# A change to a kernel

A Trainium2 kernel in raw Bass. Each change is traced through the code before it is run; then its result is given, and at the end why.

## The inputs

From the reference program:

~~~python
D_MODEL = 1024
BATCH = 1
SEQ = 256
DEPTH = 2
SSD_HEADS = 16
SSD_HEAD_DIM = 64
SSD_WIDTH = SSD_HEADS * SSD_HEAD_DIM
SSD_GROUPS = 4
SSD_STATE = 128
CONV_K = 4
SSD_CHUNK = 128
CONV_DIM = SSD_WIDTH + 2 * SSD_GROUPS * SSD_STATE
ATT_HEADS = 16
ATT_HEAD_DIM = 64
ATT_WIDTH = ATT_HEADS * ATT_HEAD_DIM
ATT_BRANCHES = ((128, 1), (512, 4), (2048, 16))
BAND_BLOCK = 128
MIX_WIDTH = SSD_WIDTH + ATT_WIDTH
IN_PROJ = SSD_WIDTH + CONV_DIM + SSD_HEADS + 3 * ATT_WIDTH
D_FF = 2816
EPS = 1e-6
DEPTH_2 = 1
CONV_DIM_2 = 512
CONV_WIDTH = 31
GLA_HEADS = 4
GLA_DK = 128
GLA_DV = 256
GLA_LOWRANK = 16
GLA_TAU = 16.0
GLA_CHUNK = 64
QK_DIM = GLA_HEADS * GLA_DK
V_DIM = GLA_HEADS * GLA_DV
N_BRANCH = 2
N_GROUPS = 4
EXPERTS_PER_GROUP = 8
N_EXPERTS = N_GROUPS * EXPERTS_PER_GROUP
TOP_K = 2
D_EXPERT = 512
N_MOD = 6
IN_SIZES = (2 * CONV_DIM_2, QK_DIM, QK_DIM, V_DIM, V_DIM, GLA_LOWRANK, N_BRANCH * D_MODEL)
_drawn_inputs = setup_inputs
def setup_inputs(seed=0):
    out = dict(first_inputs(seed))
    for name, value in second_inputs(seed + 1).items():
        if name != "x":
            out[name + "_2"] = value
    return out
def setup_inputs(seed=0):
    import zlib
    import numpy as np
    out = dict(_drawn_inputs(seed))
    spreads = {}
    factors = {'ffn1_norm': 3.5,
     'd_skip': 5.963,
     'ssd_norm': 3.205,
     'q_norm': 8.0,
     'k_norm': 8.0,
     'ffn2_norm': 5.293,
     'b_ada_2': 4.612,
     'g_norm1_2': 6.376,
     'b_dw_2': 64.0,
     'g_conv_ln_2': 64.0,
     'b_conv_ln_2': 200.0,
     'b_conv_pw_2': 157.92,
     'w_a2_2': 3.524,
     'b_a2_2': 34.582,
     'g_gla_norm_2': 8.0,
     'g_norm2_2': 5.044,
     'b_router_g_2': 22.965,
     'b_router_e_2': 80.078}
    for name, (base, spread) in spreads.items():
        noise = np.random.default_rng([zlib.crc32(name.encode()), seed]).standard_normal(out[name].shape)
        drawn = base * np.exp(spread * noise) if base else spread * noise
        out[name] = __import__('jax').numpy.asarray(drawn.astype(out[name].dtype))
    for name, factor in factors.items():
        out[name] = (out[name] * factor).astype(out[name].dtype)
    return out
~~~

## The kernel

This version passes the check below. Parts that the changes do not touch are left out, as marked.

~~~python
import itertools
from contextlib import ExitStack
import concourse.bass as bass
from concourse import mybir
import numpy as np
F32 = mybir.dt.float32
F32R = mybir.dt.float32r
U32 = mybir.dt.uint32
ALU = mybir.AluOpType
ACT = mybir.ActivationFunctionType
AX_X = mybir.AxisListType.X
P = 128
SEQ = 256
NT = SEQ // P
D = 1024
KD = D // P
DEPTH = 2
# ... lines 18 to 41 left out
GH = 4
# ... lines 43 to 48 left out
N_GROUPS = 4
PER_GROUP = 8
EXPERTS = N_GROUPS * PER_GROUP
D_EXPERT = 512
CPE = D_EXPERT // P
CAP = 64
LEVELS = (64, 32, 16, 8, 4, 2, 1)
PIECES = 8
SH1, SC1, GA1, SH2, SC2, GA2, SHF, SCF = range(PIECES)
B_ADA, B_C, B_N1, B_N2, B_NF, B_PW, B_GLA, B_DW, B_LG, B_LB, B_A2 = 0, 64, 72, 80, 88, 96, 104, 112, 116, 120, 124
N_COLC = CONV_W * NC2
K_ID, K_TRI, K_NEG, K_CNT, K_IOTA = 0, 128, 256, 640, 1024
N_CONST = 1088
def constants():
# ... lines 63 to 69 left out
    iota = np.broadcast_to(np.arange(CAP) + 1.0, (P, CAP))
# ... lines 71 to 97 left out
def two_blocks(nc, d, out):
# ... lines 99 to 113 left out
    U1 = 3 * DEPTH
    A1 = 4 * DEPTH
# ... lines 116 to 127 left out
    FILL, RING, ROWD = Order(fills), Order(slots), Order(rows_d)
    AF = attention_fills()
    ctx = ExitStack()
    with ctx:
        def sb(name, shape, dt=F32):
            return ctx.enter_context(nc.sbuf_tensor(name, shape, dt))
        def sem(name):
            return ctx.enter_context(nc.semaphore(name))
        with nc.sbuf_tensor("ring", [P, SLOTS, SLOT], F32) as ring, \
                nc.sbuf_tensor("ring_d", [P, SLOTS, SLOT_D], F32) as ring_d, \
                nc.sbuf_tensor("arena", [P, ARENA], F32) as arena:
# ... lines 139 to 173 left out
        xnT = sb("xnT", [P, KD, SEQ])
        konst = sb("konst", [P, N_CONST])
        ones = sb("ones", [P, P])
# ... lines 177 to 183 left out
        wr = sb("wr", [P, KD, N_GROUPS + EXPERTS])
# ... lines 185 to 201 left out
        stat = sb("stat", [P, 64])
        ss, std, rstd, half_rstd = stat[:, 0:2], stat[:, 2:4], stat[:, 4:6], stat[:, 6:8]
        gate_s = part([2, SEQ])
        hid = part([2, SEQ])
        xsc = part([NT, D])
# ... lines 207 to 209 left out
        after = at[0]
# ... lines 211 to 216 left out
        after = at[0]
# ... lines 218 to 255 left out
        graw = part([GH, SEQ])
        bcum = part([GH, SEQ])
# ... lines 258 to 273 left out
        rg = graw
        rgs = bcum
# ... lines 276 to 279 left out
        merged_h, merged_l = in_rT, in_v2
        def w2_high_home(b):
            if b % 3 < 2:
                a = ring_d_low[:, 2 * (b % 3):2 * (b % 3) + 2, :].rearrange("p a b -> p (a b)")
# ... lines 284 to 290 stand in the diff
        y2 = part([NT, D])
        rowf = part([3, D])
        assert at[0] <= ARENA, at[0]
        at[0] = A_X + 2 * KD * SEQ
# ... lines 295 to 299 left out
        EP = EXPERTS + 2
        comb, place = route(EP), route(EP)
# ... lines 302 to 305 left out
        sel = part([NT, 2 * CAP])
# ... lines 307 to 310 left out
        out_e = part([D])
        selw = part([NT, 2 * CAP])
        selT = part([SEQ])
# ... lines 314 to 326 left out
        acc = ctx.enter_context(nc.psum_tensor("acc", [P, NT, D], F32))
        misc = ctx.enter_context(nc.psum_tensor("misc", [P, 4, 512], F32))
        ident = konst[:, K_ID:K_ID + P]
# ... lines 330 to 340 left out
        filled = sem("filled")
        drained = [sem(f"drained{b}") for b in range(4)]
        acc_free = sem("acc_free")
        acc_half = sem("acc_half")
        x_ready = sem("x_ready")
# ... lines 346 to 396 left out
        merged_ready = sem("merged_ready")
# ... lines 398 to 400 left out
        w2_high = sem("w2_high")
        w2_low = sem("w2_low")
        pc_read = sem("pc_read")
# ... lines 404 to 410 stand in the diff
        y_final = sem("y_final")
        mask_ready = sem("mask_ready")
        flag_ready = sem("flag_ready")
        sel_ready = sem("sel_ready")
# ... lines 415 to 429 left out
        dve_step = sem("dve_step")
# ... lines 431 to 434 left out
        def wait_filled(eng, m):
            eng.wait_ge(filled, fill_count(m))
# ... lines 437 to 439 left out
        def wait_drained(eng, m0, i=0, j=0):
            m = m0 + j
            eng.wait_ge(drained[m % 4], i + (m // 4 + 1))
# ... lines 443 to 498 left out
        def wait_pair_filled(eng, i, k):
            eng.wait_ge(filled, i * FILLS + (FILLED0 + k))
# ... lines 501 to 511 left out
        def by_part(a):
            return a.rearrange("p (q k) -> p k q", k=KD)
        def token(t):
            return u2[:, t, :].rearrange("p (k q) -> p k q", k=KD)
        block = ctx.enter_context(nc.Block())
        @block.sync
        def _(sp):
# ... lines 519 to 529 left out
            def load_down(n0, i, j, down, row):
                claim_d(n0, i, j)
                s = (n0 + j) % SLOTS
                sp.dma_start(ring_d[:, s, :], down[bass.ds(row, P), :]).then_inc(loaded_d[s], LOAD)
# ... lines 534 to 614 left out
        def _(pe):
# ... lines 616 to 619 left out
            def claim_bank(m0, i=0, j=0):
                m = m0 + j
                if m >= 4 or not isinstance(i, int):
                    pe.wait_ge(drained[m % 4], i + m // 4)
                return bank_of(m)
# ... lines 625 to 627 left out
            def turn(m0, src, groups):
                for q in groups:
                    b = claim_bank(m0 + q)
                    for kk in range(2):
                        for t in range(NT):
                            k = 2 * q + kk
                            mm = pe.transpose(b[:, kk * SEQ + t * P:kk * SEQ + (t + 1) * P],
                                              src[:, t, k * P:(k + 1) * P], ident)
                    mm.then_inc(filled, 1)
            def turn_rows(u):
                for q in range(4):
                    if not u:
                        for t in range(NT):
                            pe.wait_ge(x_in[t], 16)
                    else:
                        pe.wait_ge(x_ready, 2 * (u - 1) + q // 2 + 1)
                    turn(FILL["norm", u], x, [q])
# ... lines 645 to 650 left out
            def norm(u):
# ... lines 652 to 655 left out
            def gate_up(m0, n0, i, c, u=None):
                b = claim_bank(m0, i, c)
                for g in range(2):
# ... lines 659 to 661 left out
                    cs = slice(c % 2 * P, (c % 2 + 1) * P)
# ... lines 663 to 668 left out
            def down(m0, n0, d0, g0, i, c, start, stop):
# ... lines 670 to 676 left out
                for t, cc in quarters:
                    ts = slice(t * P, (t + 1) * P)
                    cs = slice(cc * 512, (cc + 1) * 512)
# ... lines 680 to 711 left out
            def cols_split(m, j):
# ... lines 713 to 719 left out
                for c in range(2):
                    cs = slice(c * P, (c + 1) * P)
# ... lines 722 to 744 left out
            def ssd_and_projections(l, a):
# ... lines 746 to 752 left out
                for j in range(8 - X_SPLIT, 8):
# ... lines 754 to 756 left out
                    for c in range(2):
                        cs = slice(c * P, (c + 1) * P)
# ... lines 759 to 833 left out
                for q in range(2):
# ... lines 835 to 839 left out
                    mm.then_inc(filled, 1)
                project(l, FILL["v", l, 3], 15)
            def attention_and_out(l, a):
                m0 = FILL["att", l]
                n0 = RING["wout", l]
                def scores(h):
# ... lines 846 to 849 left out
                    pe.matmul(b[:, P:3 * P], q[:, P:SEQ], k, start=True, stop=True).then_inc(filled, 1)
                def turn_weights(h):
# ... lines 852 to 855 left out
                    mm.then_inc(filled, 1)
# ... lines 857 to 888 left out
                for h in range(HEADS + 3):
# ... lines 890 to 897 left out
                    if h == 0:
                        pe.wait_ge(acc_free, a)
# ... lines 900 to 910 left out
            def modulation(p):
# ... lines 912 to 915 left out
                mm.then_inc(filled, 1)
            def w_in2():
# ... lines 918 to 921 left out
                mm.then_inc(filled, 1)
                for j in range(4):
                    cols_split(FILL["qk2", j], j)
                    if j == 0:
                        wait_drained(pe, FILL["a1"])
                        for q in range(2):
# ... lines 928 to 932 left out
                            mm.then_inc(filled, 1)
# ... lines 934 to 952 left out
            def pairs(k):
# ... lines 954 to 958 left out
                for t in range(NT):
# ... lines 960 to 968 left out
                    mm.then_inc(filled, 1)
            def cross():
# ... lines 971 to 976 left out
                mm.then_inc(filled, 1)
            def attended():
# ... lines 979 to 984 left out
                for h in range(GH):
# ... lines 986 to 993 left out
                    mm.then_inc(filled, 1)
            def squares():
                pe.wait_ge(o_sq, 1)
                for q in range(2):
# ... lines 998 to 1002 left out
                    mm.then_inc(filled, 1)
            def moment(k, name, src):
# ... lines 1005 to 1008 left out
                mm.then_inc(filled, 1)
            def conv_branch():
                pe.wait_ge(zs_ready, 1)
                for j in range(2):
# ... lines 1013 to 1015 left out
                    for q in range(2):
# ... lines 1017 to 1022 left out
                        mm.then_inc(freed[n % SLOTS] if q else filled, 1)
# ... lines 1024 to 1026 left out
            def turned_columns():
# ... lines 1028 to 1030 left out
                pe.transpose(b[0:3 * KD, P:2 * P], gains[:, :, :].rearrange("p a b -> p (a b)"), ident)\
                    .then_inc(filled, 1)
# ... lines 1033 to 1036 left out
                mm.then_inc(filled, 1)
            def w_out2():
                pe.wait_ge(acc_free, A1)
                def parts_in(r):
                    pe.wait_ge(w2_low, W2_SPLIT.index(30 + r) + 1)
                    pe.wait_ge(merged_ready, r + 1)
                def part_of(r, kk, c):
                    k = 2 * r + kk
                    cs = slice(c * 512, (c + 1) * 512)
# ... lines 1046 to 1060 left out
                for c in range(2):
                    for r in range(2, 4):
# ... lines 1063 to 1065 left out
                        for kk in range(2):
                            mm = part_of(r, kk, c)
                        if c == 1:
                            mm.then_inc(freed[n % SLOTS], 1)
# ... lines 1070 to 1094 stand in the diff
                pe.matmul(b[:, 2 * EXPERTS:3 * EXPERTS], ones[:, :], chosen[:, 0, :], start=True, stop=False)
                pe.matmul(b[:, 2 * EXPERTS:3 * EXPERTS], ones[:, :], chosen[:, 1, :], start=False, stop=True)\
                    .then_inc(filled, 1)
            def gathered_experts():
# ... lines 1099 to 1101 left out
                def gather(i, groups, before=0):
                    for q in groups:
# ... lines 1104 to 1109 left out
                        mm.then_inc(filled, 1)
# ... lines 1111 to 1122 left out
                def joined(i, half, j):
# ... lines 1124 to 1131 left out
                    mm.then_inc(filled, 1)
                def down_e(i, half, j):
                    banks = [claim3(i, j + c) for c in range(2)]
                    for c in range(CPE):
                        wait_pair_split_d(pe, low_in_d, half, i, c)
                        s = (ROWD["moe"] + c) % SLOTS
                        for cc in range(2):
                            cs = slice(cc * 512, (cc + 1) * 512)
# ... lines 1140 to 1144 left out
                            elif c == CPE - 1:
                                mm.then_inc(filled, 1)
# ... lines 1147 to 1157 left out
                pe.wait_ge(sel_ready, 1)
                gather(0, range(4), 16)
                pe.wait_ge(zero_ready, 1)
                with pe.Fori(0, EXPERTS // 2) as i:
# ... lines 1162 to 1168 left out
                    for t in range(NT):
                        pe.transpose(claim3(i, 3 + t)[:, 0:P], selw[:, t, :], ident).then_inc(filled, 1)
# ... lines 1171 to 1173 left out
                    pe.wait_ge(sel_ready, i + 2)
# ... lines 1175 to 1180 left out
            def experts():
                m0 = FILL["moe"] + 4
                def gate_up8(i, c):
# ... lines 1184 to 1196 left out
                    mm.then_inc(filled, 1)
# ... lines 1198 to 1201 left out
                def down8(i, c):
# ... lines 1203 to 1208 left out
                    for t in range(NT):
                        for q in range(2):
                            mm = pe.matmul(acc[:, t, q * 512:(q + 1) * 512], h[:, t * P:(t + 1) * P],
# ... lines 1212 to 1216 left out
                def two_experts(i, last):
                    for c in range(2 * CPE):
                        if not (last and c == 2 * CPE - 1):
                            gate_up8(i, c + 1)
# ... lines 1221 to 1227 stand in the diff
                gate_up8(0, 0)
                with pe.Fori(0, EXPERTS // 2 - 1) as i:
                    two_experts(i, False)
                two_experts(EXPERTS // 2 - 1, True)
            def params():
                pe.wait_ge(params_in, N_PARAMS * 16)
                for i, n in enumerate((N_COLA, N_COLA, P, N_COLC)):
                    b = claim_bank(FILL["params"] + i)
                    pe.transpose(b[:, 0:n], rows[0:n, i, :], ident[0:n, 0:n]).then_inc(filled, 1)
# ... lines 1237 to 1239 left out
            pe.transpose(acc[:, 1, 512:512 + 2 * KD], first_rows, ident[0:2 * KD, 0:2 * KD]).then_inc(first_turned, 1)
            for l in range(DEPTH):
# ... lines 1242 to 1247 left out
                turn_rows(3 * l + 1)
# ... lines 1249 to 1251 left out
                turn_rows(3 * l + 2)
                modulation(4 * l + 2)
                ffn(2 * l + 1, 4 * l + 3, 3 * l + 2)
            modulation(4 * DEPTH - 1)
            norm(U1)
            turned_columns()
# ... lines 1258 to 1267 stand in the diff
                gathered_experts()
            with pe.Else():
                experts()
        @block.gpsimd
        def _(pool):
# ... lines 1273 to 1309 left out
            for p in range(PIECES):
                for k in range(KD):
                    u = p * KD + k
                    pool.wait_ge(ada_in[k % 2], 16 * (u // 2 + 1))
                    row = w_ada[:, k % 2, :]
                    if k == 0:
                        if p:
                            pool.wait_ge(filled, fill_count(FILL["mod", p - 1]))
                        if p % 4 == 1:
                            pool.wait_ge(conv_done, NX * (p // 4 + 1))
                        pool.tensor_scalar(ada, row, cact[:, 0:1], None, ALU.mult).then_inc(ada_used, 1)
                        pool.wait_ge(ada_used, u + 1)
                    else:
                        pool.tensor_scalar(row, row, cact[:, k:k + 1], None, ALU.mult).then_inc(pool_step, 1)
                        pool.wait_ge(pool_step, p * (KD - 1) + k)
                        pool.tensor_tensor(ada, ada, row, ALU.add).then_inc(ada_used, 1)
                        pool.wait_ge(ada_used, u + 1)
                    if u + 2 < PIECES * KD:
                        load((u + 2) // KD, (u + 2) % KD)
                pool.nop().then_inc(ada_ready, 1)
            pool.wait_ge(modt_ready, 1)
            pool.dma_start(rows_d2[0:PIECES * KD, :], modt[0:PIECES * KD, 0:P]).then_inc(rows_out, 16)
            pool.dma_start(rows_d2[PIECES * KD:, :], modt[0:3 * KD, P:2 * P]).then_inc(rows_out, 16)
# ... lines 1333 to 1349 stand in the diff
            def step(ins):
                n[0] += 1
                ins.then_inc(act_step, 1)
                return n[0]
            for i, src in enumerate((d["ffn1_norm"][0], d["c_2"][0])):
                act.dma_start(first_rows[i * KD:(i + 1) * KD, :], src.rearrange("(k p) -> k p", p=P))\
                    .then_inc(first_in, 16)
            act.dma_start(konst[:, :], d["consts"]).then_inc(konst_in, 16)
            act.wait_ge(first_turned, 1)
            act.activation(first[:, :, :].rearrange("p a b -> p (a b)"), acc[:, 1, 512:512 + 2 * KD], ACT.Copy)\
# ... lines 1360 to 1362 left out
            def norm(u, gain, dst=xnT, shift=None):
                act.wait_ge(var_ready, u + 1)
                act.activation(std, ss, ACT.Sqrt).then_inc(std_ready, 1)
                if gain:
                    turned(FILL["norm", u], (0, 2), dst, 0, gain, shift)
            def rows_high(u, gain):
                for q in range(4):
                    wait_filled(act, FILL["norm", u] + q)
# ... lines 1371 to 1375 left out
            def rms(u, after_it):
                act.activation(stat[:, 16 + 4 * u:18 + 4 * u], konst[:, K_CNT:K_CNT + 2], ACT.Sqrt)
                act.wait_ge(var_ready, u + 1)
                act.activation(std, ss, ACT.Sqrt).then_inc(std_ready, 1)
                act.activation(stat[:, 18 + 4 * u:20 + 4 * u], konst[:, K_CNT:K_CNT + 2], after_it)
                act.wait_ge(row_done, u + 1)
                act.activation(row_rstd[:, :], acc[:, 0, 0:SEQ], ACT.Copy).then_inc(row_ready, 1)
# ... lines 1383 to 1402 left out
            def gate(m0, i, j):
                act.wait_ge(filled, i * 4 + fill_count(m0 + j))
# ... lines 1405 to 1430 left out
            def ssd_and_projections(l):
# ... lines 1432 to 1434 left out
                for q in range(4):
                    wait_drained(act, FILL["norm", 3 * l + 1] + q)
                act.activation(xh[:, :, :], xnT[:, :, :], ACT.Copy).then_inc(xs_high, 1)
# ... lines 1438 to 1545 left out
            def w_in2():
# ... lines 1547 to 1564 left out
                for q in (1, 3):
                    wait_drained(act, FILL["norm", U1] + q)
                act.activation(u2h, xnT[:, :, :], ACT.Copy).then_inc(u2_high, 1)
# ... lines 1568 to 1627 left out
            def gathered_experts():
# ... lines 1629 to 1637 left out
                def copy3(i, j, dst, src):
                    act.activation(dst, src, ACT.Copy).then_inc(drained[(M0 + j) % 4], 1)
# ... lines 1640 to 1657 left out
                def tokens(i, groups, turn_=0):
                    for q in groups:
                        wait_pair_filled(act, i, F_TOKENS[q] if turn_ == 0 else q - 3)
                        act.activation(ue[:, 2 * q:2 * q + 2, :, 0:CAP],
                                       bank_of(M0 + TOKENS[q])[:, 0:2 * P].rearrange("p (a b c) -> p a b c", a=2, b=2),
                                       ACT.Copy).then_inc(ue_high, 1)
# ... lines 1664 to 1722 left out
            for l in range(DEPTH):
# ... lines 1724 to 1729 left out
                if not l:
                    for i, dst in enumerate((cola[:, 0, :], cola[:, 1, :], colb[:, :], colc[:, :])):
                        m = FILL["params"] + i
                        wait_filled(act, m)
                        act.activation(dst, bank_of(m)[:, 0:dst.shape[1]], ACT.Copy).then_inc(drained[m % 4], 1)
# ... lines 1735 to 1753 left out
            act.nop().then_inc(modt_ready, 1)
# ... lines 1755 to 1757 left out
            act.wait_ge(var_ready, U1 + 2)
            act.activation(std, ss, ACT.Sqrt).then_inc(std_ready, 1)
# ... lines 1760 to 1775 left out
            for t in range(NT):
                act.wait_ge(var_ready, U1 + 3 + t)
                act.activation(std[:, t:t + 1], ss[:, t:t + 1], ACT.Sqrt).then_inc(std_ready, 1)
# ... lines 1779 to 1783 left out
        def _(dve):
            n = [0]
            def step(ins):
                n[0] += 1
                ins.then_inc(dve_step, 1)
                return n[0]
            def after_step(s):
                dve.wait_ge(dve_step, s)
            def link(ins):
                after_step(step(ins))
            def turned(m0, groups, dst, first, gain, shift=None):
                for q in groups:
                    wait_filled(dve, m0 + q)
                    b = bank_of(m0 + q)
                    for kk in range(2):
                        k = 2 * q + kk
                        src = b[:, kk * SEQ:(kk + 1) * SEQ]
                        if shift:
                            ins = dve.tensor_scalar(dst[:, first + k, :], src, gain(k), shift(k), ALU.mult, ALU.add)
                        else:
                            ins = dve.tensor_scalar(dst[:, first + k, :], src, gain(k), None, ALU.mult)
                    ins.then_inc(drained[(m0 + q) % 4], 1)
            def rms(u):
                for t in range(NT):
# ... lines 1808 to 1813 stand in the diff
                dve.nop().then_inc(rstd_ready, 1)
            def norm(u, gain, shift=None):
                rms(u)
                for t in range(NT):
                    ins = dve.tensor_scalar(xsc[:, t, :], x[:, t, :], rstd[:, t:t + 1], None, ALU.mult)
                ins.then_inc(xsc_ready, 1)
                if gain:
                    turned(FILL["norm", u], (1, 3), xnT, 0, gain, shift)
            def rows_low(u, gain):
                m0 = FILL["norm", u]
# ... lines 1824 to 1827 left out
                for q in range(4):
                    dve.wait_ge(xh_ready, 4 * (u - u // 3) + q + 1 if u % 3 == 0 else 4 * (u - u // 3 - 1) + q + 1)
                    b = bank_of(m0 + q)
                    for kk in range(2):
                        k = 2 * q + kk
                        ins = dve.scalar_tensor_tensor(out=xl[:, k, :], in0=b[:, kk * SEQ:(kk + 1) * SEQ],
# ... lines 1834 to 1859 left out
            def ffn(f, u):
# ... lines 1861 to 1864 left out
                def chunk(i, j, more_):
                    dve.wait_ge(filled, i * 4 + fill_count(m0 + j))
# ... lines 1867 to 1885 left out
            def add_x(u, factor, wait_last):
                for c in range(2):
# ... lines 1888 to 1891 left out
                    cs = slice(c * 512, (c + 1) * 512)
# ... lines 1893 to 1896 left out
                    dve.nop().then_inc(x_ready, 1)
                dve.nop().then_inc(acc_free, 1)
            def heads_of(ap, n):
                return ap.rearrange("p (h e) -> p h e", h=n)
            def ssd_and_projections(l):
# ... lines 1902 to 1911 left out
                for q in range(NX // 4):
# ... lines 1913 to 1941 left out
                    for k in range(CONV_K - 1):
                        for ch in chunks:
                            after_step(last[ch])
                            ins = dve.scalar_tensor_tensor(out=xc[:, ch, :], in0=xraw[:, ch, k:k + SEQ],
# ... lines 1946 to 1955 left out
                for t in range(NT):
                    ins = dve.scalar_tensor_tensor(out=dr[:, t * HEADS:(t + 1) * HEADS],
# ... lines 1958 to 1968 left out
                for t in range(NT):
                    hs = slice(t * HEADS, (t + 1) * HEADS)
                    ins = dve.scalar_tensor_tensor(out=adt[:, hs], in0=dtv[:, hs], scalar=-1.0,
# ... lines 1972 to 1986 left out
                dve.nop().then_inc(nac_ready, 1)
# ... lines 1988 to 1999 left out
                def decays(s):
# ... lines 2001 to 2011 left out
                    dve.nop().then_inc(seg_ready, 1)
# ... lines 2013 to 2044 left out
                for t in range(NT):
                    ins = dve.tensor_tensor(heads_of(qk[:, t, :], 32), heads_of(qk[:, t, :], 32),
# ... lines 2047 to 2050 left out
                for t in range(NT):
                    for c in range(2):
                        cs = slice(c * 512, (c + 1) * 512)
# ... lines 2054 to 2056 left out
                for q in range(2):
# ... lines 2058 to 2064 left out
                    cs = slice(q * 512, (q + 1) * 512)
# ... lines 2066 to 2158 left out
            def level(s, part_):
# ... lines 2160 to 2171 left out
                else:
                    ev = e.rearrange("p (h s) -> p h s", h=GH)
                    if part_ == 0:
                        dve.tensor_tensor(ev[:, :, 0:P], bcum[:, :, P - 1:P].to_broadcast([P, GH, P]),
                                          bcum[:, :, 0:P], ALU.subtract)
                        dve.tensor_copy(ev[:, :, P:SEQ], bcum[:, :, P:SEQ]).then_inc(lev_ready, 1)
# ... lines 2178 to 2189 left out
            def branches():
# ... lines 2191 to 2212 left out
                for k in range(len(LEVELS) + 1):
# ... lines 2214 to 2216 left out
                    if k == 4:
# ... lines 2218 to 2221 left out
                        dve.nop().then_inc(pc_read, 1)
# ... lines 2223 to 2257 left out
                dve.nop().then_inc(var2, 1)
# ... lines 2259 to 2265 left out
                dve.nop().then_inc(z_out, 1)
# ... lines 2267 to 2279 left out
                dve.nop().then_inc(var2, 1)
# ... lines 2281 to 2293 left out
                for k in range(KD):
                    ins = dve.scalar_tensor_tensor(out=oT[:, k, :], in0=oT[:, k, :],
# ... lines 2296 to 2303 left out
            def merge():
                for j in range(8):
                    wait_drained(dve, FILL["gates", j])
                for q in range(4):
# ... lines 2308 to 2312 left out
                    for c in range(2):
                        k = 2 * q + c
                        ins = dve.scalar_tensor_tensor(out=merged[:, k, :], in0=bank_of(m)[:, c * SEQ:(c + 1) * SEQ],
# ... lines 2316 to 2319 left out
                for q in range(4):
# ... lines 2321 to 2329 left out
                    dve.tensor_tensor(merged_l[:, ks, :], merged[:, ks, :], merged_h[:, ks, :].bitcast(F32),
                                      ALU.subtract).then_inc(merged_ready, 1)
# ... lines 2332 to 2335 left out
                dve.tensor_tensor(join, ident[:, 0:CAP], ident[:, CAP:P], ALU.add).then_inc(zero_ready, 1)
# ... lines 2337 to 2340 left out
                for c in range(2):
                    if c:
                        wait_slot_read(dve, RING["wout2"] + 3)
                    else:
                        dve.wait_ge(acc_half, U1 + 1)
                    cs = slice(c * 512, (c + 1) * 512)
                    for t in range(NT):
                        s = step(dve.tensor_tensor(xsc[:, t, cs], acc[:, t, cs], garow[:, cs], ALU.mult))
                    for t in range(NT):
                        after_step(s - 1 + t)
# ... lines 2351 to 2357 stand in the diff
                    m = FILL["router"] + t
                    wait_filled(dve, m)
                    dve.scalar_tensor_tensor(out=logit[:, t, :], in0=bank_of(m)[:, 0:n36], scalar=rstd[:, t:t + 1],
                                             in1=br[:, :], op0=ALU.mult, op1=ALU.add).then_inc(drained[m % 4], 1)
                for t in range(NT):
                    wait_drained(dve, FILL["router"] + t)
                lg, le = logit[:, :, 0:N_GROUPS], logit[:, :, N_GROUPS:]
                def first_max(score, width, top, mark):
                    link(dve.tensor_reduce(top, score, AX_X, ALU.max))
                    link(dve.tensor_tensor(mark, score, top.to_broadcast([P, NT, width]), ALU.is_equal))
# ... lines 2368 to 2384 left out
                dve.tensor_tensor(rt_gd, lg, rt_mg.to_broadcast([P, NT, N_GROUPS]), ALU.subtract)
                dve.tensor_tensor(rt_pd, rt_m2, rt_m1, ALU.subtract).then_inc(rt_in, 1)
            def weighing():
                dve.wait_ge(rt_exp, 1)
                link(dve.tensor_reduce(rt_m, rt_ge, AX_X, ALU.add))
                link(dve.scalar_tensor_tensor(out=rt_m, in0=rt_pe, scalar=1.0, in1=rt_m, op0=ALU.add, op1=ALU.mult))
                link(dve.reciprocal(rt_m, rt_m))
                cv = comb[:, :, 0:EXPERTS]
                for t in range(NT):
# ... lines 2394 to 2403 stand in the diff
                b = bank_of(m)
                link(dve.tensor_reduce(number[:, 0, :], b[:, 2 * EXPERTS:3 * EXPERTS], AX_X, ALU.max))
                dve.tensor_scalar(flag[:, :], number[:, 0, :], CAP + 0.5, None, ALU.is_lt).then_inc(flag_ready, 1)
# ... lines 2407 to 2423 stand in the diff
                def low(i, half, x):
                    wait_pair_split(dve, high_in, half, i, x)
                    s = (RING["moe"] + x) % SLOTS
# ... lines 2427 to 2448 left out
                def outs(i, half):
                    rows_ = slice(half * CAP, (half + 1) * CAP)
                    for c in range(2):
                        cs = slice(c * 512, (c + 1) * 512)
# ... lines 2453 to 2456 left out
                def tokens(i, groups):
                    for q in groups:
                        dve.wait_ge(ue_high, i * 4 + (4 + q + 1))
                        j = TOKENS[q]
                        dve.tensor_tensor(ue[:, 2 * q:2 * q + 2, :, CAP:2 * CAP],
                                          bank_of(M0 + j)[:, 0:2 * P].rearrange("p (a b c) -> p a b c", a=2, b=2),
                                          ue[:, 2 * q:2 * q + 2, :, 0:CAP].bitcast(F32), ALU.subtract)\
                            .then_inc(drained[(M0 + j) % 4], 1)
# ... lines 2465 to 2471 stand in the diff
                def pair(i, last):
                    i2 = i * 2
                    hidden_e(i, 0)
# ... lines 2475 to 2477 left out
                    choose(i2 + 2)
                    if not last:
                        weigh(i2 + 2, i + 1)
# ... lines 2481 to 2485 left out
                    tokens(i, range(2))
                    hidden_e(i, 1)
                    if not last:
                        low(i + 1, 0, 0)
                    tokens(i, range(2, 4))
                    if last:
# ... lines 2492 to 2503 stand in the diff
                first_weights(0)
                with dve.Fori(0, EXPERTS // 2 - 1) as i:
                    pair(i, False)
                pair(EXPERTS // 2 - 1, True)
                for t in range(NT):
                    dve.wait_ge(scattered, t + 1)
                    for c in range(2):
                        cs = slice(c * 512, (c + 1) * 512)
                        ins = dve.tensor_tensor(y2[:, t, cs], acc[:, t, cs], rowf[:, 0, cs], ALU.mult)
                    ins.then_inc(y_ready, 1)
            def experts():
# ... lines 2515 to 2523 left out
                def add_expert(i, half):
                    dve.wait_ge(acc_free, i * 2 + (A1 + 1 + half))
                    wait_pair_summed(dve, half, i, CPE - 1)
                    for t in range(NT):
                        for c in range(2):
                            cs = slice(c * 512, (c + 1) * 512)
                            e = i * 2 + half
                            w = comb[:, t, e:e + 1] if isinstance(e, int) else comb[:, t, bass.ds(e, 1)]
                            ins = dve.scalar_tensor_tensor(out=y2[:, t, cs], in0=acc[:, t, cs], scalar=w,
# ... lines 2533 to 2535 left out
                dve.nop().then_inc(sel_ready, 1)
# ... lines 2537 to 2540 left out
                with dve.Fori(0, EXPERTS // 2 - 1) as i:
                    for half in range(2):
                        hidden8(i, CPE * (half + 1))
                        add_expert(i, half).then_inc(acc_free, 1)
                        for j in range(1, CPE):
                            hidden8(i, CPE * (half + 1) + j)
                i = EXPERTS // 2 - 1
                hidden8(i, CPE)
                add_expert(i, 0).then_inc(acc_free, 1)
# ... lines 2550 to 2556 stand in the diff
                for t in range(NT):
                    dve.wait_ge(y_ready, t + 1)
                    link(dve.tensor_tensor(x[:, t, :], x[:, t, :], y2[:, t, :], ALU.add))
                    link(dve.tensor_tensor_reduce(xsc[:, t, :], x[:, t, :], x[:, t, :], 1.0, 0.0,
                                                  ALU.mult, ALU.add, ss[:, t:t + 1]))
                    dve.tensor_scalar(ss[:, t:t + 1], ss[:, t:t + 1], 1.0 / D, EPS, ALU.mult, ALU.add)\
                        .then_inc(var_ready, 1)
                for t in range(NT):
                    dve.wait_ge(std_ready, U1 + 3 + t)
# ... lines 2566 to 2568 left out
                    dve.tensor_tensor(x[:, t, :], xsc[:, t, :], rowf[:, 2, :], ALU.add).then_inc(y_final, 1)
            dve.memset(ones[:, :], 1.0).then_inc(ones_set, 1)
# ... lines 2571 to 2597 left out
            after_step(s)
            dve.nop().then_inc(gains_ready, 1)
            norm(U1, lambda k: gains[:, 0, k:k + 1], shift=lambda k: mod[:, SH1, k:k + 1])
            m = FILL["shift"]
            wait_filled(dve, m)
            dve.tensor_tensor(br[:, :], br[:, :], bank_of(m)[:, 0:N_GROUPS + EXPERTS], ALU.add)\
                .then_inc(drained[m % 4], 1)
            wait_drained(dve, m)
# ... lines 2606 to 2617 stand in the diff
            with dve.If(few > 0):
                gathered_experts()
            n[0] = steps
            with dve.Else():
# ... lines 2622 to 2649 left out
~~~

## The check

Each version is built for the chip and then run in the instruction-level simulator with its race detector on. The run must end, and the outputs must be finite and agree with the reference within bounds. A version can fail by a data race, a semaphore race, a deadlock, NaN or inf, wrong values, a read of memory that it has not written, or a refusal by the build. The simulator fills memory that was never written with NaN and refuses most reads of bytes that still belong to an earlier tile.

## Change 1, to the kernel above

~~~diff
--- before.py
+++ after.py
@@ -284,7 +284,7 @@
             else:
                 a = (in_rT if W2_SPLIT[b] < 8 else in_pc).rearrange("p a b -> p (a b)")
             return a.rearrange("p (k f) -> p k f", k=KD)
-        garow, g1row = (a.rearrange("p a b -> p (a b)") for a in (graw, bcum))
+        garow = graw.rearrange("p a b -> p (a b)")
         shrow = lev_qk[:, 1, :]
         rows_d2 = nc.dram_tensor("rows_scratch", [PIECES * KD + 3 * KD, P], F32, kind="Internal").ap()
         at[0] = here + 4 * GH * SEQ + 2 * GH * P + GH * P + KD * SEQ
@@ -404,7 +404,8 @@
         rows_out = sem("rows_out")
         garow_in = sem("garow_in")
         rows_in = sem("rows_in")
-        gained = sem("gained")
+        rows_turned = sem("rows_turned")
+        rows_read = sem("rows_read")
         zeroed = sem("zeroed")
         rt_in = sem("rt_in")
         rt_exp = sem("rt_exp")
@@ -1070,25 +1071,42 @@
                         elif r == 3:
                             mm.then_inc(acc_half, 1)
             def acc_cleared():
-                pe.wait_ge(acc_free, A1 + 1)
                 pe.wait_ge(zeroed, 1)
-                for t in range(NT):
-                    for c in range(2):
+                for c in range(2):
+                    pe.wait_ge(rows_read, c + 1)
+                    for t in range(NT):
                         pe.matmul(acc[:, t, c * 512:(c + 1) * 512], selT[:, t * P:(t + 1) * P],
                                   out_e[:, c * 512:(c + 1) * 512], start=True, stop=True, skip_group_check=True)
-            def router():
+            def turns_and_router():
+                def turned_again(half):
+                    for t in range(NT):
+                        for k in range(half * KD // 2, (half + 1) * KD // 2):
+                            mm = pe.transpose(acc[:, t, k * P:(k + 1) * P], xnT[:, k, t * P:(t + 1) * P], ident)
+                    mm.then_inc(rows_turned, 1)
+                def logits(half):
+                    for k in range(half * KD // 2, (half + 1) * KD // 2):
+                        if k % 2 == 0:
+                            wait_drained(pe, FILL["norm", U1 + 1] + k // 2)
+                        for t in range(NT):
+                            mm = pe.matmul(banks[t][:, 0:N_GROUPS + EXPERTS], xnT[:, k, t * P:(t + 1) * P],
+                                           wr[:, k, :], start=(k == 0), stop=(k == KD - 1))
+                            if k == KD - 1:
+                                mm.then_inc(filled, 1)
+                def turns(half):
+                    pe.wait_ge(x_ready, 2 * U1 + half + 1)
+                    turn(FILL["norm", U1 + 1], x, range(2 * half, 2 * half + 2))
+                turns(0)
                 banks = [claim_bank(FILL["router"] + t) for t in range(NT)]
-                for k in range(KD):
-                    if k % 2 == 0:
-                        wait_drained(pe, FILL["norm", U1 + 1] + k // 2)
-                    for t in range(NT):
-                        mm = pe.matmul(banks[t][:, 0:N_GROUPS + EXPERTS], xnT[:, k, t * P:(t + 1) * P], wr[:, k, :],
-                                       start=(k == 0), stop=(k == KD - 1))
-                        if k == KD - 1:
-                            mm.then_inc(filled, 1)
+                logits(0)
+                turns(1)
+                turned_again(0)
+                logits(1)
+                turned_again(1)
             def count():
+                b = claim_bank(FILL["count"])
+                for _ in range(14):
+                    pe.matmul(b[:, 0:P], ones[:, :], ones[:, :], start=True, stop=True)
                 pe.wait_ge(mask_ready, 1)
-                b = claim_bank(FILL["count"])
                 pe.matmul(b[:, 0:EXPERTS], tri, chosen[:, 0, :], start=True, stop=True)
                 pe.matmul(b[:, EXPERTS:2 * EXPERTS], tri, chosen[:, 1, :], start=True, stop=False)
                 pe.matmul(b[:, EXPERTS:2 * EXPERTS], ones[:, :], chosen[:, 0, :], start=False, stop=True)
@@ -1221,7 +1239,7 @@
                         if c % CPE == 0:
                             pe.wait_ge(acc_free, i * 2 + (A1 + 1 + c // CPE))
                         down8(i, c)
-                pe.wait_ge(sel_ready, 1)
+                pe.wait_ge(sel_ready, 2)
                 turn(FILL["moe"], u2, range(4))
                 for q in range(4):
                     wait_drained(pe, FILL["moe"] + q)
@@ -1258,10 +1276,9 @@
             w_in2()
             conv_branch()
             w_out2()
-            turn_rows(U1 + 1)
-            router()
+            turns_and_router()
+            count()
             acc_cleared()
-            count()
             pe.wait_ge(flag_ready, 1)
             few = pe.value_load(flag[0:1, 0:1], min_val=0, max_val=1)
             with pe.If(few > 0):
@@ -1333,17 +1350,14 @@
             pool.wait_ge(rows_out, 32)
             pool.wait_ge(og_ready, 1)
             wait_slot_read(pool, RING["pw"] + 1)
-            for i, (row, dst) in enumerate(((GA1, garow), (PIECES + 1, g1row), (SH2, shrow), (GA2, rowf[:, 0, :]),
+            for i, (row, dst) in enumerate(((GA1, garow), (SH2, shrow), (GA2, rowf[:, 0, :]),
                                             (PIECES + 2, rowf[:, 1, :]), (SHF, rowf[:, 2, :]))):
                 pool.dma_start(dst, rows_d2[row * KD:(row + 1) * KD, :].rearrange("k p -> (k p)").partition_broadcast(P))\
                     .then_inc(rows_in if i else garow_in, 16)
-            pool.wait_ge(rows_in, 5 * 16)
+            pool.wait_ge(rows_in, 4 * 16)
             pool.wait_ge(acc_free, A1 + 1)
-            for t in range(NT):
-                pool.tensor_tensor(token(t), by_part(x[:, t, :]), by_part(g1row), ALU.mult).then_inc(gained, 1)
-                if t == 0:
-                    pool.memset(selT, 0.0)
-                    pool.memset(out_e, 0.0).then_inc(zeroed, 1)
+            pool.memset(selT, 0.0)
+            pool.memset(out_e, 0.0).then_inc(zeroed, 1)
         @block.scalar
         def _(act):
             n = [0]
@@ -1808,6 +1822,8 @@
                     s = step(dve.tensor_tensor_reduce(xsc[:, t, :], x[:, t, :], x[:, t, :], 1.0, 0.0,
                                                       ALU.mult, ALU.add, ss[:, t:t + 1]))
                 after_step(s)
+                inverse_rms(u)
+            def inverse_rms(u):
                 dve.tensor_scalar(ss, ss, 1.0 / D, EPS, ALU.mult, ALU.add).then_inc(var_ready, 1)
                 dve.wait_ge(std_ready, u + 1)
                 link(dve.reciprocal(rstd, std))
@@ -2351,7 +2367,12 @@
                         last = step(dve.tensor_tensor(x[:, t, cs], x[:, t, cs], xsc[:, t, cs], ALU.add))
                     after_step(last)
                     dve.nop().then_inc(x_ready, 1)
+                    for t in range(NT):
+                        s = step(dve.tensor_tensor_reduce(xsc[:, t, cs], x[:, t, cs], x[:, t, cs], 1.0, 0.0, ALU.mult,
+                                                          ALU.add, stat[:, 8 + 2 * c + t:9 + 2 * c + t]))
                 dve.nop().then_inc(acc_free, 1)
+                after_step(s)
+                link(dve.tensor_tensor(ss, stat[:, 8:10], stat[:, 10:12], ALU.add))
             def routing():
                 n36 = N_GROUPS + EXPERTS
                 for t in range(NT):
@@ -2394,10 +2415,15 @@
                     link(dve.scalar_tensor_tensor(out=cv[:, t, :], in0=mark2[:, t, :], scalar=rt_pe[:, t, :],
                                                   in1=mark1[:, t, :], op0=ALU.mult, op1=ALU.add))
                     link(dve.tensor_scalar(cv[:, t, :], cv[:, t, :], rt_m[:, t, :], None, ALU.mult))
-            def token_rows(t):
-                dve.wait_ge(gained, t + 1)
-                link(dve.scalar_tensor_tensor(out=token(t), in0=token(t), scalar=rstd[:, t:t + 1],
-                                              in1=by_part(shrow), op0=ALU.mult, op1=ALU.add))
+            def token_rows(c):
+                dve.wait_ge(rows_turned, c + 1)
+                cs, qs = slice(c * 512, (c + 1) * 512), slice(c * 64, (c + 1) * 64)
+                for t in range(NT):
+                    s = step(dve.scalar_tensor_tensor(out=token(t)[:, :, qs], in0=by_part(acc[:, t, cs]),
+                                                      scalar=rstd[:, t:t + 1], in1=by_part(shrow[:, cs]),
+                                                      op0=ALU.mult, op1=ALU.add))
+                after_step(s)
+                dve.nop().then_inc(rows_read, 1)
             def placing():
                 m = FILL["count"]
                 wait_filled(dve, m)
@@ -2407,17 +2433,17 @@
                 dve.tensor_tensor(place[:, :, 0:EXPERTS], b[:, 0:2 * EXPERTS].rearrange("p (t e) -> p t e", t=NT),
                                   chosen, ALU.mult).then_inc(drained[m % 4], 1)
                 wait_drained(dve, m)
+            iota = konst[:, K_IOTA:K_IOTA + CAP]
+            def both_of(a, e):
+                two = a[:, :, e:e + 2] if isinstance(e, int) else a[:, :, bass.ds(e, 2)]
+                return two.unsqueeze(3).to_broadcast([P, NT, 2, CAP])
+            def by_half(a):
+                return a.rearrange("p t (h c) -> p t h c", h=2)
+            def choose(e):
+                dve.tensor_tensor(by_half(sel), iota.unsqueeze(1).unsqueeze(1).to_broadcast([P, NT, 2, CAP]),
+                                  both_of(place, e), ALU.is_equal).then_inc(sel_ready, 1)
             def gathered_experts():
                 g0 = 2 * DEPTH * NF
-                iota = konst[:, K_IOTA:K_IOTA + CAP]
-                def both_of(a, e):
-                    two = a[:, :, e:e + 2] if isinstance(e, int) else a[:, :, bass.ds(e, 2)]
-                    return two.unsqueeze(3).to_broadcast([P, NT, 2, CAP])
-                def by_half(a):
-                    return a.rearrange("p t (h c) -> p t h c", h=2)
-                def choose(e):
-                    dve.tensor_tensor(by_half(sel), iota.unsqueeze(1).unsqueeze(1).to_broadcast([P, NT, 2, CAP]),
-                                      both_of(place, e), ALU.is_equal).then_inc(sel_ready, 1)
                 def weigh(e, i):
                     dve.wait_ge(sel_ready, i + 1)
                     dve.tensor_tensor(by_half(selw), by_half(sel), both_of(comb, e), ALU.mult).then_inc(selw_ready, 1)
@@ -2465,7 +2491,10 @@
                 def first_weights(i, outs_of=None):
                     for x in range(1, 4):
                         low(i, 0, x)
-                    if outs_of is not None:
+                    if outs_of is None:
+                        weighing()
+                        weigh(0, 0)
+                    else:
                         outs(outs_of, 1)
                     for c in range(CPE):
                         low_d(i, 0, c)
@@ -2492,12 +2521,8 @@
                         outs(i, 1)
                     else:
                         first_weights(i + 1, i)
-                choose(0)
-                weighing()
-                weigh(0, 0)
-                tokens(-1, range(1))
                 low(0, 0, 0)
-                tokens(-1, range(1, 4))
+                tokens(-1, range(4))
                 for j in (-5, -2, -1):
                     wait_pair_drained(dve, 0, j - 4)
                     dve.nop().then_inc(drained[(M0 + j) % 4], 1)
@@ -2550,7 +2575,7 @@
                 for j in range(1, CPE):
                     hidden8(i, CPE + j)
                 add_expert(i, 1).then_inc(sel_ready, 1)
-                dve.wait_ge(sel_ready, 2)
+                dve.wait_ge(sel_ready, 3)
                 for t in range(NT):
                     dve.tensor_tensor(y2[:, t, :], y2[:, t, :], rowf[:, 0, :], ALU.mult).then_inc(y_ready, 1)
             def final():
@@ -2606,12 +2631,13 @@
             decays2()
             branches()
             merge()
-            rms(U1 + 1)
-            dve.wait_ge(rows_in, 5 * 16)
+            inverse_rms(U1 + 1)
+            dve.wait_ge(rows_in, 4 * 16)
+            token_rows(0)
             routing()
-            token_rows(0)
             token_rows(1)
             placing()
+            choose(0)
             dve.wait_ge(flag_ready, 1)
             few = dve.value_load(flag[0:1, 0:1], min_val=0, max_val=1)
             steps = n[0]
~~~

### Trace

1. Hunks in order.
- `g1row` goes; `garow = graw.rearrange(...)` stays.
- Semaphore `gained` goes; `rows_turned` and `rows_read` come.
- PE: `acc_cleared` waits `rows_read`. `turns_and_router` interleaves turns, logits and transposes of `xnT` into `acc`. `count` gains 14 matmuls.
- PE `experts`: `sel_ready` 1 becomes 2.
- PE order: `count()` now precedes `acc_cleared()`.
- Pool: five row DMAs, `rows_in` 64; the gained products go; the memsets stay.
- DVE: `inverse_rms` is split out of `rms`; `merge` takes half-row sums into `stat[:, 8:12]`.
- DVE: `token_rows(c)` reads `acc`; `choose` moves up; `weighing`/`weigh` move into `first_weights`; prologue tokens are reordered; `sel_ready` 2 becomes 3; the main sequence changes.

2. Row DMAs. Five entries remain: i=0 signals `garow_in`, i=1..4 signal `rows_in`, so 4*16=64. Pool and DVE both wait `4 * 16`. Any further wait on `rows_in` lies in unprinted lines.

3. Sums in `merge`. For c=0, t=0,1 the columns are 8 and 9; for c=1, 10 and 11. `stat[:, 8:10] + stat[:, 10:12]` gives both t in order, and `stat` has 64 columns with printed others at 0:8 and from 16. Does the reduce read an x half still being written? `after_step(last)` stands before it. Its output `xsc[:, t, cs]` was read by that same add, and c=1 writes the other half. After the loop `s` is the last reduce, so `after_step(s)` covers all four; the add is linked before `inverse_rms` reads `ss`. The Trainium skill's VectorE page says a same-engine read after write needs a semaphore; each here has one.

4. `inverse_rms(U1 + 1)` increments `var_ready`, which ACT awaits at `U1 + 2`, and waits `std_ready` at U1+2. The counts match the old `rms(U1 + 1)`.

5. Banks of the interleaved fills. `turns(0)` waits `x_ready` 2*U1+1 and fills norm groups 0,1; `turns(1)` waits 2*U1+2 and fills 2,3. These are the old values. Take the norm fills as m, m+1, m+2, m+3, then router m+4, m+5. Router banks are those of norm 0,1, and their claim waits for just those drains. `logits(0)` leaves two groups open while `turns(1)` writes the banks of m+2, m+3. Can a transpose's flag clear an open group? Different banks, so no. `filled` rises norm 0,1,2,3, router 0,1, the unchanged order.

6. Who drains norm U1+1? In the old code the DVE made no `turned` call there and the router still completed, so ACT drains all four groups; those lines are left out. Whether ACT does so before or after its `var_ready` wait, the DVE sends `var_ready` before it blocks on `rows_turned`. No cycle from that.

7. `turned_again(0)` writes `acc` banks (t, first half). Could the DVE still be reading `acc`? PE has passed `x_ready` 2*U1+2, whose nop follows the c=1 waits on the products that read `acc`. Its `xnT` k=0..3 were awaited as drained in `logits(0)`; k=4..7 in `logits(1)` before `turned_again(1)`. `acc[:, t, k*P:(k+1)*P]` stays in one 2 KiB bank, fp32 into fp32. Transposes write PSUM from PE, legal.

8. `token_rows(0)` reads banks (t,0) while PE may write (t,1): different banks, so the PSUM collision rule is kept. Shapes: `by_part(acc[:, t, cs])` splits 512 as q=64, k=8, giving [P,8,64]; `token(t)[:, :, qs]` is [P,8,64]; `shrow[:, cs]` gives the same. For c=1, feature 512+8q'+k lands at q=64+q', and `qs` starts at 64. One PSUM input, one SBUF input: legal.

9. Values. `acc` holds `xnT` turned back. Is `xnT` x times the gain, without shift and rstd? Routing multiplies logits by `rstd` and adds `br`, into which the FILL["shift"] product is added, so `xnT` must be unscaled and unshifted; the gain line is unseen. The dropped `PIECES + 1` row was the matching gain. Token = gain*x*rstd+shift, as before.

10. The removed `gained` wait also ordered Pool's write of `u2` against the DVE. The DVE now writes alone, after `rows_in` and `rows_turned`, so no second writer remains. PE's reads in `gather` follow `sel_ready` 1 from `choose(0)`, later than both `after_step(s)`.

11. `acc_cleared` lost `acc_free`; `rows_read` c+1 comes after the DVE steps reading half c, which is stronger. `zeroed` still guards `selT` and `out_e`. The memsets start at `acc_free` A1+1 as before; the reduces now in flight at that nop touch `x`, `xsc`, `stat`, and old `rms` also wrote `xsc` after it.

12. Circular wait? PE: turned_again(0), logits(1), turned_again(1), count waits `mask_ready`. DVE: token_rows(0) needs the first, routing needs logits(1), token_rows(1) needs the second, placing needs count. Monotone. `acc_cleared` then needs `rows_read` 2, already issued.

13. The 14 matmuls write `b[:, 0:P]` in the claimed count bank; every column later read, 0:96, begins with `start=True` again. `ones` is long set. Harmless.

14. `choose(0)` writes `sel` before the branch. Its `place` read follows `wait_drained(dve, m)`. Value: 1; gathered PE waits 1, then i+2; weigh waits i+1: consistent. In `experts` the nop makes 2, the last add 3, and waits are 2 and 3. A value of 2 needs both `choose` and the nop. The bytes under `sel` cannot be placed from the printed lines.

15. `weighing` moved: `outs_of is None` occurs only in `first_weights(0)`, outside the Fori; later calls pass i. Step totals in the branch stay equal. Does PE need `selw` before the lows? Its transposes sit inside the Fori after unprinted work; weights are needed there too, and lows wait only on splits in the printed lines.

16. Prologue tokens: `low(0, 0, 0)` now precedes tokens(0). The nops take j=-5,-2,-1, so the four tokens likely sit at -7,-6,-4,-3, with q0 and q3 in one bank. Then PE's q3 waits for the drain after `low`. A hang needs ACT to copy q3 before splitting the first weight. ACT's order is left out; the old DVE order, low before tokens 1..3, fits a split made early, but does not prove it. This remains the one open risk.

17. Weighing: no printed line fails. The riskiest new access is `turned_again(0)` into `acc`, closed by `pe.wait_ge(x_ready, 2 * U1 + half + 1)` with half=1, and its reuse by `pe.wait_ge(rows_read, c + 1)`. A deadlock from step 16 would come next. The forecast is a pass.

Verdict before the run: it passes the check (chance of passing: 80 in 100).

### Result

The version passed the check. It also gave the right result on a Trainium2 chip.

## Why change 1 passed

A near version failed with a data race:

~~~text
RaceCondition: Single-core race (core 0)
READ(arena) without proper synchronization with prior op WRITE(arena) which is Pool instruction #236, but this READ is only synchronized with Pool instructions through #228.
Prior Instruction I-8822 :  PL Memset wait:S[merged_ready]>=4 out=[dt.float32@arena_set+16640:[[32512, 128], [1, 256]]] mode=Const constant=0 
Current Instruction I-12967 : DVE TensorTensor wait:S[acc_half]>=7 out=[dt.float32@arena_set+1024:[[32512, 128], [1, 512]]] in=[dt.float32@acc_set:[[2048, 128], [1, 512]], dt.float32@arena_set+16640:[[32512, 128], [1, 512]]] op=AluOpType.mult  update:S[dve_step]++1
~~~

From that version to this one:

~~~diff
--- before.py
+++ after.py
@@ -1356,5 +1356,5 @@
                     .then_inc(rows_in if i else garow_in, 16)
             pool.wait_ge(rows_in, 4 * 16)
-            pool.wait_ge(merged_ready, 4)
+            pool.wait_ge(acc_free, A1 + 1)
             pool.memset(selT, 0.0)
             pool.memset(out_e, 0.0).then_inc(zeroed, 1)
~~~

The place that the near version breaks is Pool's clearing of `selT`. The message shows the Memset writing 256 elements from `arena_set+16640`. The DVE TensorTensor, `acc` times a 512-element arena row into `xsc`, reads from that same offset. That row is the first half of `garow`, so `selT` reuses garow's bytes. The printed allocations leave out the offsets; the message supplies the overlap.

`pool.wait_ge(acc_free, A1 + 1)` keeps it right. In `merge` both halves' products `tensor_tensor(xsc[:, t, cs], acc[:, t, cs], garow[:, cs], ALU.mult)` are awaited by `after_step(s - 1 + t)` and the additions by `after_step(last)`. Only after both halves does `dve.nop().then_inc(acc_free, 1)` run, so no `garow` read remains.

The near version waited `merged_ready` 4 instead. The DVE raises that in the split loop, before the products, the first half of which waits `acc_half` 7 (U1+1, with U1 = 6). The Memset therefore stood before the read with no order between them, and the product could multiply by zeros. The deciding rule is from the code and message: a write to reused bytes must be ordered after their last reader has completed, here by a wait on a count raised once the DVE has awaited those reads. With `gained` removed, the memsets are Pool's first compute work behind that wait.

The trace in hindsight. The forecast was right. Step 11 decided it: "The memsets start at `acc_free` A1+1 as before". It listed `x`, `xsc` and `stat` in flight but did not name the `garow` reads that the wait protects, so the real risk closed only in part. Step 17 ranked the reuse of `acc` higher; its two waits hold on recount. One phrase is too strong: step 12 calls `rows_read` 2 "already issued" when PE reaches `acc_cleared`, but the DVE raises it in `token_rows(1)`, after `routing`, and nothing printed puts that before PE's wait. PE may still wait there; the transposes that it depends on are already issued, so the finding of no cycle stands. 

Step 9 rested on an unseen gain line, steps 5 and 6 on unseen fill order and drains, step 14 on the unseen place of `sel`, and step 16 on a guess about fills and ACT's order. The pass settles for the simulator that none of these fails on the path that the run took through `few > 0`; the correct chip result agrees on values and shows no hang.

To carry over. When a removal leaves a Pool memset as the first work behind a wait, check which earlier buffer shares its bytes and that the wait follows that buffer's last read, not merely an earlier stage of the same function.
